# A change to a kernel

A Trainium2 kernel in raw Bass. Each change is traced through the code before it is run; then its result is given, and at the end why.

## The inputs

From the reference program:

~~~python
D_MODEL = 1024
BATCH = 1
SEQ = 512
DEPTH = 1
HEAD_DIM = 64
N_ATTN_HEADS = 8
N_KV_GROUPS = 2
HEADS_PER_GROUP = N_ATTN_HEADS // N_KV_GROUPS
ATTN_WIDTH = N_ATTN_HEADS * HEAD_DIM
CONV_WIDTH = D_MODEL - ATTN_WIDTH
KV_WIDTH = N_KV_GROUPS * HEAD_DIM
N_BRANCH = 3
CMP_BLOCK = 32
CMP_STRIDE = 16
CMP_HIDDEN = 4 * HEAD_DIM
SEL_BLOCK = 64
SEL_TOPK = 16
WINDOW = 512
Q_BLOCK = 128
CONV_K = 3
D_FF = 4 * D_MODEL
IN_WIDTH = ATTN_WIDTH + 6 * KV_WIDTH + N_BRANCH * N_ATTN_HEADS + 3 * CONV_WIDTH
EPS = 1e-6
NEG = -1e30
FORCE_BONUS = 1e4
CHUNK = 64
N_MOD = 6
M_HEADS = 4
M_QK_DIM = 128
M_V_DIM = 256
M_QK_WIDTH = M_HEADS * M_QK_DIM
M_V_WIDTH = M_HEADS * M_V_DIM
CONV_WIDTH_2 = 4
A_HEADS = 8
Q_LORA = 384
KV_LORA = 256
QK_NOPE = 128
QK_ROPE = 64
V_HEAD = 128
A_V_WIDTH = A_HEADS * V_HEAD
ROPE_THETA = 10000.0
N_BRANCHES = 2
IN_SIZES = (M_QK_WIDTH, M_QK_WIDTH, M_V_WIDTH, M_V_WIDTH, M_HEADS, M_HEADS,
            Q_LORA, KV_LORA, QK_ROPE, N_BRANCHES * D_MODEL)
def setup_inputs(seed=0):
    out = dict(first_inputs(seed))
    for name, value in second_inputs(seed + 1).items():
        if name != "x":
            out[name + "_2"] = value
    return out
def setup_inputs(seed=0):
    import zlib
    import numpy as np
    out = dict(_drawn_inputs(seed))
    spreads = {}
    factors = {'g_q': 7.37,
     'g_k': 8.0,
     'b_cmp1': 8.0,
     'b_cmp2': 7.417,
     'g_out': 3.832,
     'g_ffn_norm': 3.667,
     'mod_b_2': 4.92,
     'norm1_g_2': 8.0,
     'conv_w_2': 2.841,
     'conv_b_2': 200.0,
     'igate_b_2': 200.0,
     'fgate_b_2': 7.639,
     'q_norm_g_2': 8.0,
     'kv_norm_g_2': 8.0,
     'w_uq_2': 4.741,
     'norm2_g_2': 7.352,
     'b_group_2': 7.872,
     'b_router_2': 26.764,
     'final_norm_g_2': 21.048}
    for name, (base, spread) in spreads.items():
        noise = np.random.default_rng([zlib.crc32(name.encode()), seed]).standard_normal(out[name].shape)
        drawn = base * np.exp(spread * noise) if base else spread * noise
        out[name] = __import__('jax').numpy.asarray(drawn.astype(out[name].dtype))
    for name, factor in factors.items():
        out[name] = (out[name] * factor).astype(out[name].dtype)
    return out
~~~

## The kernel

This version passes the check below. Parts that the changes do not touch are left out, as marked.

~~~python
from contextlib import ExitStack
import concourse.bass as bass
import numpy as np
from concourse import mybir
F32 = mybir.dt.float32
F32R = mybir.dt.float32r
I32 = mybir.dt.int32
ALU = mybir.AluOpType
ACT = mybir.ActivationFunctionType
AX = mybir.AxisListType
P = 128
T = 512
D = 1024
NT = T // P
# ... lines 15 to 34 left out
AH = 8
# ... lines 36 to 46 left out
def mixer_pieces():
    return ([("om", j) for j in range(2)] + [("qk", j) for j in range(4)] + [("om", j) for j in (2, 3)] + [("vm", j) for j in range(4)]
            + [("c3", j) for j in range(3)]
            + [(n, j) for j in range(4) for n in ("gm", "bm")]
            + [("qn", 0), ("qn", 1), ("qr",), ("va",), ("kn",)]
# ... lines 52 to 76 left out
TAB2 = columns([("cos", NT * 32), ("sin", NT * 32), ("causal", T), ("chunk", T)])
CON = columns([("ident", P), ("tri", P), ("one", 1), ("mhalf", 1)])
BIAS = columns([("alibi", NH * T), ("cmpb", NT * NH * 32), ("cmpm", NT * 32)])
# ... lines 80 to 82 left out
def plan_groups():
# ... lines 84 to 95 left out
    for n in range(12):
        g += [(w, i, "v") for w, i in CMP_STEPS.get(4 * n - CMP_LAG, ())]
        i, k = divmod(n, 6)
# ... lines 99 to 118 left out
    g += [("h2", i, "va"[i // NT]) for i in range(2 * NT)]
# ... lines 120 to 125 left out
    g += [("cum", 0, "v")]
    g += [("crow", h, "v") for h in range(MH)]
    g += [("vm", t, "a") for t in range(8)]
    for i in range(6):
        g += [("c3", i, "a")]
        if i in (2, 3, 5):
            g += [("yT", {2: 0, 3: 2, 5: 4}[i] + n, "v") for n in range(2)]
    g += [("gm", 0, "a"), ("yT", 6, "v"), ("yT", 7, "v"), ("gm", 1, "a")]
    for j in range(4):
        if j:
            g += [("gm", 2 * j + f, "a") for f in range(2)]
        g += [("bm", 2 * j + f, "v") for f in range(2)]
    g += [("cT2", f, "v") for f in range(5)]
    g += [("qn", h, "a") for h in range(AH)]
    g += [("krT", 0, "v")]
    g += [("qr", t, "v") for t in range(NT)]
    g += [("va", i, "a") for i in range(6)]
    g += [("qrT", t, "v") for t in range(NT)]
    g += [("kn", h, "a") for h in range(AH)]
    g += [("va", i, "a") for i in (6, 7)]
    g += [("yaT", i, "v") for i in range(6)]
    g += [("ga", 0, "a"), ("yaT", 6, "v"), ("yaT", 7, "v"), ("ga", 1, "a")]
    for j in range(4):
        if j:
            g += [("ga", 2 * j + f, "a") for f in range(2)]
        g += [("ba", 2 * j + f, "v") for f in range(2)]
    g += [("g1r", i, "a") for i in range(2)]
    g += [("g2r", i, "a") for i in range(2)]
    g += [("wout", i, "v") for i in range(8)]
    g += [("xT", n, "v" if n in (5, 7) else "a") for n in range(2 * NT)]
    g += [("gr", 0, "v"), ("grT", 0, "v")]
    g += [("cnt", 0, "v"), ("rank", 0, "v"), ("pstart", 0, "v"), ("slots", 0, "v")]
    return g
GROUPS = plan_groups()
GIDX = {(w, i): n for n, (w, i, _) in enumerate(GROUPS)}
GRING = 3
ATTENTION_BANKS = ("qr", "down", "om", "vm", "wout")
def bank_plan():
    where, before, last, ring = [], [], {}, 0
# ... lines 165 to 170 stand in the diff
        where.append(b)
        before.append(last.get(b))
        last[b] = n
    return where, before
WHERE, BEFORE = bank_plan()
def last_groups():
    out = {}
    for p in first_pieces() + ffn_pieces() + [("mod", m) for m in range(MOD_PIECES)] + mixer_pieces():
        k = p[0]
        if k in ("kcvc", "ksvs", "kwvw"):
            out[p] = GIDX[k, 1]
        elif k == "q":
            out[p] = GIDX[p, 1]
        elif k == "cmp":
            out[p] = GIDX["cmp1", 2 * p[1] + p[2]]
        elif k in ("hc", "cg", "bg"):
            out[p] = GIDX[k, 2 * p[1] + 1]
        elif k == "wo":
            out[p] = GIDX[k, 4 * p[1] + 3]
        elif k == "mod":
            out[p] = GIDX[p]
        elif k in ("om", "vm", "wout"):
            half, part = divmod(p[1], 2)
            out[p] = GIDX[k, 4 * half + (NT - 1 if part else 0)]
        elif k == "down":
            half, part = divmod(p[2], 2)
            out[p] = GIDX[k, (p[1] * 2 + half) * 4 + (NT - 1 if part else 0)]
        elif k in ("c3", "gm", "bm", "ga", "ba"):
            out[p] = GIDX[k, 2 * p[1] + 1]
        elif k == "qk":
            out[p] = GIDX[k, 2 * p[1] + 1]
        elif k == "qn":
            out[p] = GIDX[k, 4 * p[1] + 3]
        elif k in ("qr", "kn", "va"):
            out[p] = GIDX[k, 3 if k == "qr" else 7]
        else:
            out[p] = GIDX[k, 2 * (4 * p[1] + p[2]) + 1]
    return out
LAST = last_groups()
# ... lines 210 to 212 left out
def build(nc, x, wp, par_d, con_d, smw_d, bias_d, par2_d, smw2_d, tab2_d, tab3_d, wexp, out):
    with ExitStack() as ctx:
        def sb(name, n, dt=F32):
            return ctx.enter_context(nc.sbuf_tensor(name, [P, n], dt))
        sems = {}
        def S(name):
            if name not in sems:
                sems[name] = ctx.enter_context(nc.semaphore(name))
            return sems[name]
# ... lines 222 to 227 left out
        with ExitStack() as early:
            third = early.enter_context(nc.sbuf_tensor("third", [P, 2 * PIECE], F32R))
            early.enter_context(nc.sbuf_tensor("below_keys", [P, 12416 - 2 * PIECE], F32))
            keys = early.enter_context(nc.sbuf_tensor("keys", [P, 4096], F32R))
        with ExitStack() as late:
            late.enter_context(nc.sbuf_tensor("below_route", [P, 13824], F32))
            route = late.enter_context(nc.sbuf_tensor("route", [P, 258], F32R))
        arena = sb("arena", 18560)
        with ExitStack() as dense:
            def part(name, n, dt=F32R):
                return dense.enter_context(nc.sbuf_tensor(name, [P, n], dt))
            wh, wl = part("wh", 2 * PIECE), part("wl", 2 * PIECE)
            Hh, Hl = part("Hh", KT * T), part("Hl", KT * T)
            Yh, Yl = part("Yh", KT * T), part("Yl", KT * T)
# ... lines 242 to 359 left out
        qn = AR(4096, 4096).rearrange("p (h n) -> p h n", h=AH)
        qrT = AR(8192, 2048).rearrange("p (c n) -> p c n", c=4)
        krT = AR(10240, 512)
        chunk = AR(10752, 512)
# ... lines 364 to 367 left out
        kn = AR(11264, 4096).rearrange("p (h n) -> p h n", h=AH)
        SP3 = AR(15360, 1024).rearrange("p (r n) -> p r n", r=2)
# ... lines 370 to 372 left out
        va = Xv
# ... lines 374 to 378 left out
        xn_rows = nc.dram_tensor("xn_rows", (T, D), F32).ap()
        y_rows = nc.dram_tensor("y_rows", (2 * T * 2, D // 2), F32).ap()
# ... lines 381 to 428 left out
        def half_rows(v):
            return slice(BS * (v // 2), BS * (v // 2) + BS)
# ... lines 431 to 436 left out
        G = [ctx.enter_context(nc.psum_tensor(f"G{i}", [P, 512], F32)) for i in range(GRING)]
        SA = [ctx.enter_context(nc.psum_tensor(f"SA{i}", [P, 512], F32)) for i in range(2)]
        PB = [ctx.enter_context(nc.psum_tensor(f"PB{i}", [P, 512], F32)) for i in range(2)]
        OB = ctx.enter_context(nc.psum_tensor("OB", [P, 512], F32))
        BANKS = G + SA + PB
        TABLES = dict(smw=16, bias=32, second_tables=64, causal=80, cos=96, chunk=112, tab3=128, final_g=144)
        SPL = {p: n for n, p in enumerate(split_pieces())}
        ORDER = all_pieces()
        def wait_group(eng, what, i):
            eng.wait_ge(S("group_filled"), GIDX[what, i] + 1)
            return BANKS[WHERE[GIDX[what, i]]]
        def free_group(ins, what, i):
            ins.then_inc(S("bank_freed_" + GROUPS[GIDX[what, i]][2]), 1)
        def wait_freed(eng, what, i):
            e, n = freed_count(GIDX[what, i])
            eng.wait_ge(S("bank_freed_" + e), n)
        def wait_used(eng, p):
            eng.wait_ge(S("group_filled"), LAST[p] + 1)
        VECTOR_LOWS = (5, 7)
        THIRD = 5
        def split_pair(s):
            if s == THIRD:
                return third[:, 0:PIECE], third[:, PIECE:2 * PIECE]
            a = ((s + (s > THIRD)) % 2) * PIECE
            return wh[:, a:a + PIECE], wl[:, a:a + PIECE]
        def held_until(s):
            return None if s == THIRD else s - 3 if THIRD < s <= THIRD + 2 else s - 2
        def raw_slot(p):
            if p[0] == "mod":
                n, slot = p[1], mraw[:, (p[1] % 2) * PIECE:(p[1] % 2 + 1) * PIECE]
                return slot, S(f"mod_loaded{n % 2}"), n // 2 + 1
            n = SPL[p]
            return raw[:, (n % 2) * PIECE:(n % 2 + 1) * PIECE], S(f"raw_loaded{n % 2}"), n // 2 + 1
        def wait_raw(eng, p):
            slot, loaded, count = raw_slot(p)
            eng.wait_ge(loaded, 16 * count)
            return slot
        units = [(ty, q, h) for ty in range(2) for q in range(NT) for h in range(NH)]
        munits = [(h, q) for h in range(MH) for q in range(NT)]
# ... lines 476 to 481 stand in the diff
            return a.unsqueeze(3).to_broadcast([P, NT, NEG_, EG])
        XT = [G[0], G[1]]
        GU, AB = [G[2], SA[0]], [SA[1], PB[0]]
        YB = [PB[1], OB]
        TILE_BANKS = {1: SA, 2: [G[0], G[1]]}
        def xg_count(b):
            return 16 * (b // AHEAD) + 16
        def slot_count(b):
            return 16 * (b // NSLOT) + 16
        def over_slot(v):
            s = (NE - WS + v) % NSLOT
            return s, 16 * len(range(s, NE, NSLOT))
        def SPsq(f):
            return AR(10368 + 512 * (f if f < 3 else 1), 512)
        block = ctx.enter_context(nc.Block())
        @block.sync
        def _(sp):
            def expert_gu(b):
                sp.dma_start(wgu[b % NSLOT], wexp[b, :, 0:2 * PIECE]).then_inc(S(f"gu_loaded{b % NSLOT}"), 16)
            def expert_dn(b):
                sp.dma_start(wdn[b % NSLOT], wexp[b, :, 2 * PIECE:WE]).then_inc(S(f"down_loaded{b % NSLOT}"), 16)
            def x_tile(t):
                sp.dma_start(Xv[:, t:t + 1, :], x.rearrange("(t p) n -> p t n", p=P)[:, t:t + 1, :]).then_inc(S(f"tile_loaded{t}"), 16)
            sp.dma_start(con[:, :], con_d).then_inc(S("con_loaded"), 16)
            x_tile(0)
            x_tile(1)
            sp.dma_start(par[:, :], par_d).then_inc(S("par_loaded"), 16)
            x_tile(2)
            x_tile(3)
            for n, p in enumerate(ORDER):
                if p[0] == "mod":
                    if p[1] == 0:
                        sp.wait_ge(S("ss_attn"), 1)
                        wait_group(sp, "wo", 0)
                    if p[1] >= 2:
                        sp.wait_ge(S("mod_summed"), p[1] - 1)
                elif SPL[p] >= 2:
                    sp.wait_ge(S("low_split"), SPL[p] - 1)
                if p == ("ga", 2):
                    sp.wait_ge(S("scores_ready"), A0 + len(aunits))
                    sp.wait_ge(S("score_biased"), A0 + len(aunits))
# ... lines 523 to 545 left out
                if p == ("va",):
                    wait_group(sp, "krT", 0)
                    wait_group(sp, "cT2", 4)
                    sp.dma_start(chunk, tab2_d[:, 768:1280]).then_inc(S("tables_loaded"), 16)
                if p == ("wout", 0):
                    sp.wait_ge(S("values_summed"), A0 + len(aunits))
# ... lines 552 to 609 left out
            for t in range(NT):
                sp.wait_ge(S("out_ready"), t + 1)
                parts = [slice(0, 512), slice(512, D)] if t == NT - 1 else [slice(0, D)]
# ... lines 613 to 617 left out
        def _(pool):
# ... lines 619 to 623 left out
            def low(p):
# ... lines 625 to 628 left out
                for q in range(4):
                    part = slice(q * (PIECE // 4), (q + 1) * (PIECE // 4))
# ... lines 631 to 687 left out
            for t in range(NT):
# ... lines 689 to 691 left out
                for q in ((0, 1), (2,), (3,), ())[t]:
                    part = slice(q * (PIECE // 4), (q + 1) * (PIECE // 4))
# ... lines 694 to 719 left out
            def gather(v, index):
                pool.indirect_dma_start(xg(v), None, xn_rows, bass.IndirectOffsetOnAxis(ap=index, axis=0),
                                        bounds_check=T - 1, oob_is_err=False).then_inc(S(f"xg_loaded{v}"), 16)
            def scatter(u, index):
                pool.indirect_dma_start(y_rows, bass.IndirectOffsetOnAxis(ap=index, axis=0), yb[:, u, :], None,
                                        bounds_check=4 * T - 1, oob_is_err=False).then_inc(S(f"y_stored{u}"), 16)
# ... lines 726 to 759 left out
        def _(act):
# ... lines 761 to 782 left out
            def tile_high(i):
                t, half = divmod(i, 2)
# ... lines 785 to 843 left out
            def unit(u):
                act.wait_ge(S("score_biased"), u + 1)
                ty, q, h = units[u]
                nk = (q + 1) * P
                act.activation(SP[:, u % 2, 0:nk], SP[:, u % 2, 0:nk], ACT.Exp, scale=-1.0, bias=nmax[:, u % 2:u % 2 + 1],
# ... lines 849 to 979 left out
            def munit(u):
                h, q = munits[u]
                nk = (q + 1) * P
                act.wait_ge(S("decay_biased"), u + 1)
                act.activation(Eb[:, u % 2, 0:nk], Eb[:, u % 2, 0:nk], ACT.Exp, scale=-1.0, bias=nm[:, u:u + 1]).then_inc(S("decay_ready"), 1)
# ... lines 985 to 988 left out
            for t in range(len(munits) + 3):
# ... lines 990 to 997 left out
                if t % 3 == 2 and t < 18:
                    i = t // 3
                    j, tp = divmod(i, 2)
# ... lines 1001 to 1010 left out
                s += 1
                for f in range(2):
                    i = 2 * j + f
                    b = wait_group(act, "gm", i)
                    if i >= 2:
                        wait_freed(act, "bm", i - 2)
                    free_group(act.activation(tg[:, f, :], b[:, :], ACT.Tanh, scale=0.5), "gm", i)
                    if i == 0:
                        mixed_high(6)
                        mixed_high(7)
                high(s)
                s += 1
                if j == 0:
                    latent_squares()
            for f in range(5):
                b = wait_group(act, "cT2", f)
                act.activation(Ch[:, f, :], b[:, :], ACT.Copy, scale=cols(par, PAR2, "g_cq")[:, f:f + 1] if f < 3 else cols(par, PAR2, "g_ckv")[:, f - 3:f - 2]).then_inc(S("cT2_high"), 1)
            for j in range(2):
                high(s)
                s += 1
                for h in range(4 * j, 4 * j + 4):
                    b = wait_group(act, "qn", h)
                    free_group(act.activation(qn[:, h, :], b[:, :], ACT.Copy), "qn", h)
            high(s)
            s += 1
            def value_rows(i):
                b = wait_group(act, "va", i)
                free_group(act.activation(va[:, i // 2, (i % 2) * 512:(i % 2 + 1) * 512], b[:, :], ACT.Copy), "va", i)
            high(s)
            s += 1
            for i in range(6):
                value_rows(i)
            for h in range(AH):
                b = wait_group(act, "kn", h)
                free_group(act.activation(kn[:, h, :], b[:, :], ACT.Copy), "kn", h)
            for i in range(6, 8):
                value_rows(i)
            def aunit(u):
                q, h = aunits[u]
                nk = (q + 1) * P
# ... lines 1051 to 1058 stand in the diff
                if t == 8:
                    high(s)
# ... lines 1061 to 1068 stand in the diff
                for f in range(2):
                    i = 2 * j + f
                    b = wait_group(act, "ga", i)
                    if i >= 2:
                        wait_freed(act, "ba", i - 2)
                    free_group(act.activation(tga[:, f, :], b[:, :], ACT.Tanh, scale=0.5), "ga", i)
                    if i == 0:
                        attended_high(3)
                high(s)
                s += 1
            for f in range(KT):
                act.wait_ge(S("merged_done"), f + 1)
                act.activation(Hhv[:, f, :], merged[:, f, :], ACT.Copy).then_inc(S("merged_high"), 1)
            for i in range(2):
                b = wait_group(act, "g1r", i)
                free_group(act.activation(g1row[:, i * 512:(i + 1) * 512], b[:, :], ACT.Copy, scale=0.5), "g1r", i)
            for i in range(2):
                b = wait_group(act, "g2r", i)
                r = slice(BS * i, BS * i + BS)
                free_group(act.activation(g2row[r, :], b[r, :], ACT.Copy, scale=0.5), "g2r", i)
            while s < len(sp_list):
                high(s)
                s += 1
            def turned(n):
                t, half = divmod(n, 2)
                b = wait_group(act, "xT", n)
                free_group(act.activation(xT[:, 4 * half:4 * half + 4, t * P:(t + 1) * P], b[:, :].rearrange("p (f n) -> p f n", f=4), ACT.Copy), "xT", n)
            wait_freed(act, "wout", 5)
            for t in range(2):
                act.activation(xn[:, t, :], Xv[:, t, :], ACT.Square, accum_out=ss2[:, t:t + 1])
            for n in range(5):
                turned(n)
            act.activation(xn[:, 2, :], Xv[:, 2, :], ACT.Square, accum_out=ss2[:, 2:3]).then_inc(S("ss_x"), 1)
            turned(6)
            act.wait_ge(S("rstd_x"), 6)
            for t in range(NT):
                act.activation(xn[:, t, :], Xv[:, t, :], ACT.Copy, scale=rstd2[:, t:t + 1]).then_inc(S("rows_normed"), 1)
            act.wait_ge(S("group_shifted"), 1)
            act.activation(gex, gsh, ACT.Exp).then_inc(S("group_exp"), 1)
# ... lines 1108 to 1143 left out
        def _(dve):
# ... lines 1145 to 1159 left out
            def low(s):
# ... lines 1161 to 1164 left out
                for q in range(4):
                    part = slice(q * (PIECE // 4), (q + 1) * (PIECE // 4))
# ... lines 1167 to 1179 left out
            def tile_low(t):
                for i in (2 * t, 2 * t + 1):
                    dve.wait_ge(S("h0_high"), i + 1)
                    fs, ts = slice(4 * (i % 2), 4 * (i % 2) + 4), slice(t * P, (t + 1) * P)
# ... lines 1184 to 1203 left out
            for c4 in range(4):
                b = wait_group(dve, "cT", c4)
                for half in range(2):
                    r = slice(64 * half, 64 * half + 64)
# ... lines 1208 to 1357 left out
            def biased(u):
                ty, q, h = units[u]
                nk = (q + 1) * P
                dve.wait_ge(S("scores_ready"), u + 1)
                if u >= 2:
                    dve.wait_ge(S("probs_transposed"), u - 1)
                dve.tensor_tensor_reduce(SP[:, u % 2, 0:nk], SA[u % 2][:, 0:nk], alibi[:, h, T - nk:T], -1.0, 3e38,
                                         ALU.add, ALU.min, nmax[:, u % 2:u % 2 + 1]).then_inc(S("score_biased"), 1)
            def copied(u):
                ty, q, h = units[u]
                nk = (q + 1) * P
# ... lines 1369 to 1371 left out
                dve.tensor_copy(PTs[:, u % 2, 0:nk], PB[u % 2][:, 0:nk]).then_inc(S("pt_copied"), 1)
            def weighted(v):
                ty, q = divmod(v, NT)
# ... lines 1375 to 1390 left out
            def conv_group(g):
                i, k = divmod(g, 6)
# ... lines 1393 to 1396 left out
                if k < 4:
# ... lines 1398 to 1402 left out
                    own(dve.scalar_tensor_tensor(conv[:, f, 1:T], ctmp_u[:, 0:T - 1], cwt[:, f, 1:2], conv[:, f, 1:T], ALU.mult, ALU.add))
                    own(dve.scalar_tensor_tensor(conv[:, f, 2:T], ctmp_u[:, 0:T - 2], cwt[:, f, 0:1], conv[:, f, 2:T], ALU.mult, ALU.add))
# ... lines 1405 to 1515 left out
            def half_low(half, t):
                dve.wait_ge(S("h2_high"), NT * half + t + 1)
                fs, ts = slice(4 * half, 4 * half + 4), slice(t * P, (t + 1) * P)
# ... lines 1519 to 1582 left out
            def mdecay(u):
                h, q = munits[u]
                nk = (q + 1) * P
                own(dve.tensor_tensor_reduce(Eb[:, u % 2, 0:nk], crow[:, h, 0:nk], causal[:, T - nk:T], -1.0, 3e38,
                                             ALU.add, ALU.min, nm[:, u:u + 1]))
                dve.tensor_scalar(nm[:, u:u + 1], nm[:, u:u + 1], 0.0, None, ALU.min).then_inc(S("decay_biased"), 1)
            def mscore(u):
                h, q = munits[u]
                nk = (q + 1) * P
                dve.wait_ge(S("scores_ready"), M0 + u + 1)
# ... lines 1593 to 1595 left out
                dve.tensor_tensor_reduce(SP2[:, u % 2, 0:nk], SA[u % 2][:, 0:nk], Eb[:, u % 2, 0:nk], MSCALE, 0.0,
                                         ALU.mult, ALU.add, den[:, u:u + 1]).then_inc(S("score_biased"), 1)
                dve.wait_ge(S("score_biased"), M0 + u + 1)
# ... lines 1599 to 1602 left out
            def mcopied(u):
                h, q = munits[u]
                nk = (q + 1) * P
# ... lines 1606 to 1608 left out
                dve.tensor_copy(PT2[:, u % 2, 0:nk], PB[u % 2][:, 0:nk]).then_inc(S("pt_copied"), 1)
# ... lines 1610 to 1641 left out
                        ins = dve.tensor_scalar(c3[:, t, CQ:CQ + CKV], c3[:, t, CQ:CQ + CKV], rsc[:, 4 + t:5 + t], None, ALU.mult)
                    ins.then_inc(S("kr_normed"), 1)
            for f in range(5):
                b = wait_group(dve, "cT2", f)
                dve.wait_ge(S("cT2_high"), f + 1)
                sc = cols(par, PAR2, "g_cq")[:, f:f + 1] if f < 3 else cols(par, PAR2, "g_ckv")[:, f - 3:f - 2]
                free_group(dve.scalar_tensor_tensor(Cl[:, f, :], b[:, :], sc, Ch[:, f, :].bitcast(F32), ALU.mult, ALU.subtract), "cT2", f)
            dve.wait_ge(S("tables_loaded"), TABLES["cos"])
            def rope(dst1, dst2, x1, x2, cs, sn, t1, t2):
                own(dve.tensor_tensor(t1, x1, cs, ALU.mult))
                own(dve.tensor_tensor(t2, x2, sn, ALU.mult))
                own(dve.tensor_tensor(dst1, t1, t2, ALU.subtract))
                own(dve.tensor_tensor(t1, x1, sn, ALU.mult))
                own(dve.tensor_tensor(t2, x2, cs, ALU.mult))
                return dve.tensor_tensor(dst2, t1, t2, ALU.add)
            tk = ropet.rearrange("p (r t n) -> p r t n", r=2, t=NT)
            kx = c3[:, :, CQ + CKV:CQ + CKV + 64]
            own(rope(kr2[:, :, 0, 0:32], kr2[:, :, 0, 32:64], kx[:, :, 0:32], kx[:, :, 32:64], cosT, sinT, tk[:, 0], tk[:, 1]))
            dve.tensor_copy(kr2[:, :, 1, :], kr2[:, :, 0, :]).then_inc(S("kr_turned"), 1)
            b = wait_group(dve, "krT", 0)
            free_group(dve.tensor_copy(krT, b[:, :]), "krT", 0)
            rt = ya.rearrange("p (r h n) -> p r h n", r=4, h=8)
            for t in range(NT):
                b = wait_group(dve, "qr", t)
                bx = b[:, :].rearrange("p (h n) -> p h n", h=8)
                dst = qrr[:, t, :].rearrange("p (h n) -> p h n", h=8)
                cs = cosT[:, t:t + 1, :].to_broadcast([P, 8, 32])
                sn = sinT[:, t:t + 1, :].to_broadcast([P, 8, 32])
                if t:
                    wait_freed(dve, "qr", t - 1)
                ins = rope(dst[:, :, 0:32], dst[:, :, 32:64], bx[:, :, 0:32], bx[:, :, 32:64], cs, sn, rt[:, 0], rt[:, 1])
                free_group(ins, "qr", t)
            for t in range(NT):
                b = wait_group(dve, "qrT", t)
                free_group(dve.tensor_copy(qrT[:, :, t * P:(t + 1) * P], b[:, :].rearrange("p (c n) -> p c n", c=4)), "qrT", t)
            dve.wait_ge(S("tables_loaded"), TABLES["chunk"])
            def abiased(u):
                q, h = aunits[u]
                nk = (q + 1) * P
# ... lines 1681 to 1687 stand in the diff
                nk = (q + 1) * P
                dve.wait_ge(S("probs_transposed"), A0 + u + 1)
                if u >= 2:
                    dve.wait_ge(S("values_summed"), A0 + u - 1)
                dve.tensor_copy(PT3[:, u % 2, 0:nk], PB[u % 2][:, 0:nk]).then_inc(S("pt_copied"), 1)
            def aout(u):
                q, h = aunits[u]
# ... lines 1695 to 1712 stand in the diff
                                                 Yhv[:, 4 * i:4 * i + 4, q * P:(q + 1) * P].bitcast(F32), ALU.subtract), "yaT", 2 * q + i)
            def merged_low(f):
                dve.wait_ge(S("merged_high"), f + 1)
                dve.tensor_tensor(Hlv[:, f, :], merged[:, f, :], Hhv[:, f, :].bitcast(F32), ALU.subtract).then_inc(S("merged_low"), 1)
            for i in range(8):
                if i == 6:
                    wait_group(dve, "ga", 7)
                    for f in range(6):
                        merged_low(f)
                b = wait_group(dve, "ba", i)
                wait_freed(dve, "ga", i)
                free_group(dve.scalar_tensor_tensor(tba[:, i % 2, :], tga[:, i % 2, :], 1.0, b[:, :], ALU.add, ALU.mult), "ba", i)
                wait_freed(dve, "ba", i)
                dve.tensor_tensor(merged[:, i, :], merged[:, i, :], tba[:, i % 2, :], ALU.add).then_inc(S("merged_done"), 1)
            for f in (6, 7):
                merged_low(f)
            def routing_tables():
                dve.wait_ge(S("tables_loaded"), TABLES["tab3"])
                dve.tensor_copy(tri_r, cols(con, CON, "tri"))
                dve.tensor_copy(one_r, one.to_broadcast([P, 2]))
                dve.tensor_scalar(second[:, 0:4], cols(tab3, TAB3, "tok")[:, 0:4], -8.0 * T, None, ALU.add)
                dve.tensor_scalar(second[:, 4:8], cols(tab3, TAB3, "tok")[:, 4:8], -7.0 * T, None, ALU.add)
                dve.memset(half_of[0:BS, :], 16.0 * T)
                dve.memset(half_of[BS:P, :], 16.0 * T + 1)
                dve.memset(slot_i.bitcast(F32), float(T))
                dve.tensor_tensor(triex[0:32, :], cols(con, CON, "tri")[0:32, 0:32], ident[0:32, 0:32], ALU.subtract)
            wait_freed(dve, "g1r", 1)
            dve.wait_ge(S("x_back"), 16)
            for half in range(2):
                for t in range(NT):
                    i = 4 * half + t
                    b = wait_group(dve, "wout", i)
                    w = wtmp[:, i % 2, :]
                    own(dve.tensor_tensor(w, b[:, :], g1row[:, half * 512:(half + 1) * 512], ALU.mult))
                    xt = Xv[:, t, half * 512:(half + 1) * 512]
                    free_group(dve.tensor_tensor(xt, xt, w, ALU.add), "wout", i)
                if half == 0:
                    routing_tables()
            square_last(xn, ss2, "wout", 7)
# ... lines 1752 to 1765 left out
            for h, bank in enumerate((SA[0], b)):
                tt = slice(2 - 2 * h, 4 - 2 * h)
# ... lines 1768 to 1819 left out
            own(dve.tensor_scalar(slot_f[:, 0:NBLK + 2], b[:, 0:NBLK + 2], -7.0 * T, -float(T), ALU.is_ge, ALU.mult))
            dve.scalar_tensor_tensor(slot_i[:, 0:NBLK + 2], b[:, 0:NBLK + 2], 8.0 * T, slot_f[:, 0:NBLK + 2], ALU.add, ALU.add).then_inc(S("slot_idx_ready"), 1)
# ... lines 1822 to 1881 left out
            def final(t):
                dve.wait_ge(S("rstd_f"), t + 1)
                if t in TILE_BANKS:
                    for half in range(2):
                        part = slice(half * 512, (half + 1) * 512)
                        ins = dve.scalar_tensor_tensor(Xv[:, t, part], TILE_BANKS[t][half][:, :], rsf[:, t:t + 1], final_g[:, part], ALU.mult, ALU.mult)
                elif t == NT - 1:
                    for half in range(2):
                        part = slice(half * 512, (half + 1) * 512)
# ... lines 1891 to 1908 left out
        def _(pe):
# ... lines 1910 to 1932 left out
            def wide_rows(what, p, i0, part, act=None, ready=None, whole=False, before=None):
                h, l = act or (Hhv, Hlv)
                a, b = (w.rearrange("p (k n) -> p k n", n=512) for w in weights(p))
                for t in range(NT):
# ... lines 1937 to 1940 left out
                    elif whole:
# ... lines 1942 to 1987 left out
            def narrow_turned(what, src, n):
                wait_freed(pe, what, 0)
                bank = group(what + "T", 0)
# ... lines 1991 to 2080 left out
            def scores(u):
                ty, q, h = units[u]
                nk = (q + 1) * P
                if u < NH:
                    wait_freed(pe, "qT", h)
                if u >= 2:
                    pe.wait_ge(S("score_biased"), u - 1)
                pe.matmul(SA[u % 2][:, 0:nk], qs(h)[:, q * P:(q + 1) * P], kTh[:, 2 * ty + h // 4, 0:nk], start=True, stop=False)
                pe.matmul(SA[u % 2][:, 0:nk], qs(h)[:, q * P:(q + 1) * P], kTl[:, 2 * ty + h // 4, 0:nk], start=False, stop=True)\
                  .then_inc(S("scores_ready"), 1)
# ... lines 2091 to 2109 left out
            def conv_quarter(t):
                nonlocal bank
                g, part = divmod(t, 4)
                i, k6 = divmod(g, 6)
# ... lines 2114 to 2183 left out
            def between(t):
                for n in ((), (3,), (4, 5), (6, 7))[t]:
                    tile_turned(*divmod(n, NT))
# ... lines 2187 to 2241 left out
            def mscores(u):
                h, q = munits[u]
                nk = (q + 1) * P
                pe.wait_ge(S("score_biased"), M0 + u - 1)
                pe.matmul(SA[u % 2][:, 0:nk], qkT[:, h, q * P:(q + 1) * P], qkT[:, MH + h, 0:nk], start=True, stop=True).then_inc(S("scores_ready"), 1)
            def mturned(u):
                h, q = munits[u]
                pe.wait_ge(S("score_biased"), M0 + u + 1)
# ... lines 2250 to 2264 left out
            def c3_third(t):
                nonlocal bank
                i, part = divmod(t, 3)
                j, tp = divmod(i, 2)
# ... lines 2269 to 2302 left out
                if j:
                    features("gm", ("gm", j), 2 * j)
                features("bm", ("bm", j), 2 * j, act=(Yhv, Ylv), source=None if j else "yT")
            pe.wait_ge(S("kr_normed"), 1)
            for f in range(5):
                transposes("cT2", f, [c3[:, t, f * P:(f + 1) * P] for t in range(NT)])
            wait_freed(pe, "cT2", 4)
            for j in range(2):
                features("qn", ("qn", j), 4 * j, ng=4, act=(Ch, Cl), kts=range(3), ncols=512)
            pe.wait_ge(S("kr_turned"), 1)
            transposes("krT", 0, [kr2[:, t].rearrange("p u n -> p (u n)") for t in range(NT)])
            def rope_rows(t, w):
                bank = group("qr", t)
                for k in range(3):
                    ins = split3(bank[:, :], (Ch[:, k, t * P:(t + 1) * P], Cl[:, k, t * P:(t + 1) * P]), (w[0][:, k, :], w[1][:, k, :]), k == 0, k == 2)
                filled(ins)
            def value_rows(i, w):
                t, half = divmod(i, 2)
                cols_ = slice(half * 512, (half + 1) * 512)
                bank = group("va", i)
                for k in range(2):
                    ins = split3(bank[:, :], (Ch[:, 3 + k, t * P:(t + 1) * P], Cl[:, 3 + k, t * P:(t + 1) * P]),
                                 (w[0][:, k, cols_], w[1][:, k, cols_]), k == 0, k == 1)
                filled(ins)
            wr = [w[:, 0:1536].rearrange("p (k n) -> p k n", n=512) for w in weights(("qr",))]
            for t in range(NT):
                rope_rows(t, wr)
            wv = [w.rearrange("p (k n) -> p k n", n=1024) for w in weights(("va",))]
            for i in range(6):
                value_rows(i, wv)
            for t in range(NT):
                wait_freed(pe, "qr", t)
                transposes("qrT", t, [qrr[:, t, c * P:(c + 1) * P] for c in range(4)])
            features("kn", ("kn",), 0, ng=8, act=(Ch, Cl), kts=range(3, 5), ncols=1024)
            for i in (6, 7):
                value_rows(i, wv)
            wait_freed(pe, "kn", 7)
            wait_freed(pe, "qrT", 3)
            wait_freed(pe, "krT", 0)
# ... lines 2342 to 2351 stand in the diff
                pe.wait_ge(S("pt_copied"), A0 + u - 1)
                for k in range(q + 1):
                    ins = pe.transpose(PB[u % 2][:, k * P:(k + 1) * P], SP3[:, u % 2, k * P:(k + 1) * P], ident)
                ins.then_inc(S("probs_transposed"), 1)
            def avalues(u):
                q, h = aunits[u]
                pe.wait_ge(S("pt_copied"), A0 + u + 1)
                if u == 0:
                    wait_freed(pe, "va", 7)
                if u:
                    pe.wait_ge(S("a_out"), u)
                for k in range(q + 1):
# ... lines 2364 to 2381 stand in the diff
            one_feature("ga", ("ga", 0), 0, 0, range(4, KT))
            attended_turned(3)
            one_feature("ga", ("ga", 0), 1, 1)
            wait_freed(pe, "yaT", 7)
            for j in range(4):
                if j:
                    features("ga", ("ga", j), 2 * j)
                features("ba", ("ba", j), 2 * j, act=(Yhv, Ylv))
            for i in range(2):
                bank = group("g1r", i)
                for k in range(4):
                    ins = pe.matmul(bank[:, k * P:(k + 1) * P], modv[:, 2, 4 * i + k:4 * i + k + 1].to_broadcast([P, P]), ident, start=True, stop=True)
                filled(ins)
            for i in range(2):
                bank = group("g2r", i)
                for k in range(4):
                    ins = pe.matmul(bank[:, k * P:(k + 1) * P], modv[:, 5, 4 * i + k:4 * i + k + 1].to_broadcast([P, P]), ident, start=True, stop=True)
                filled(ins)
            for j in range(4):
                pe.wait_ge(S("merged_low"), KT if j % 2 else KT // 2)
                wide_rows("wout", ("wout", j), 4 * (j // 2), j % 2)
            def token_turned(t):
                for half in range(2):
                    transposes("xT", 2 * t + half, [Xv[:, t, (4 * half + f) * P:(4 * half + f + 1) * P] for f in range(4)])
            for t in range(NT):
                wait_freed(pe, "wout", 4 + t)
                token_turned(t)
            for n in (5, 6, 7):
                wait_freed(pe, "xT", n)
            bank = group("gr", 0)
            for k in range(KT):
                for j in range(2):
                    ins = pe.matmul(bank[64 * j:64 * j + 36, 0:256], wgr[:, k, :], xT[:, k, 256 * j:256 * j + 256], start=k == 0, stop=k == KT - 1)
            filled(ins)
            wait_freed(pe, "gr", 0)
            bank = group("grT", 0)
            for t in range(NT):
                r = slice(64 * (t // 2), 64 * (t // 2) + 36)
                dst = (bank, SA[0])[t // 2]
                ins = pe.transpose(dst[:, t * 36:(t + 1) * 36], gr_rows[r, (t % 2) * P:(t % 2 + 1) * P], ident[r, r])
            filled(ins)
            def hold(n):
                for _ in range(n):
                    pe.matmul(SA[1][:, 0:256], ident, con[:, 0:256], start=True, stop=True)
# ... lines 2426 to 2533 left out
            for t, banks in TILE_BANKS.items():
                for half in range(2):
                    pe.matmul(banks[half][:, :], ident, Xv[:, t, half * 512:(half + 1) * 512], start=True, stop=False)
            for n, (t, banks) in enumerate(TILE_BANKS.items()):
                pe.wait_ge(S(f"first_picked{t}"), 16)
                for half in range(2):
                    pe.matmul(banks[half][:, :], weight_diag[:, n, 0, :], r12[:, t, 0, half * 512:(half + 1) * 512], start=False, stop=False)
                pe.wait_ge(S(f"tile_loaded{t}"), 32)
                for half in range(2):
                    ins = pe.matmul(banks[half][:, :], weight_diag[:, n, 1, :], r12[:, t, 1, half * 512:(half + 1) * 512], start=False, stop=True)
# ... lines 2544 to 2547 left out
def _col(v):
    return v.reshape(-1, P).T
# ... lines 2550 to 2553 left out
def _piece(inp, p):
# ... lines 2555 to 2560 left out
    if k in ("wo", "down", "om", "vm", "wout"):
        m = {"wo": inp["w_o"][0], "down": inp["w_down"][0][p[1] * D:(p[1] + 1) * D], "om": w2[:, 2048:3072], "vm": w2[:, 1024:2048],
             "wout": inp["w_out_2"][0]}[k]
        half, part = divmod(p[-1], 2)
# ... lines 2565 to 2587 left out
    if k == "qn":
# ... lines 2589 to 2591 left out
    return _kxn((ukv[:, :, :P] if k == "kn" else ukv[:, :, P:]).reshape(CKV, 1024))
# ... lines 2593 to 2606 left out
def _constants():
    p, j = np.arange(P)[:, None], np.arange(T)[None]
    con = [np.eye(P), np.triu(np.ones((P, P))), np.ones((P, 1)), np.full((P, 1), -0.5)]
    slope = np.power(np.float32(2.0), np.float32(-8.0) * np.arange(1, NH + 1, dtype=np.float32) / NH).astype(np.float32)
    dist = (p + (T - P) - j).astype(np.float32)
    alibi = np.where(dist[:, None] >= 0, -slope[None, :, None] * dist[:, None], NEG)
    tok = np.arange(T).reshape(NT, P).T
# ... lines 2614 to 2617 left out
    ang = np.arange(T, dtype=np.float32)[:, None] * inv[None]
    tab2 = [f(ang).reshape(NT, P, 32).transpose(1, 0, 2).reshape(P, -1) for f in (np.cos, np.sin)]
    j = j - (T - P)
# ... lines 2621 to 2623 left out
_OUTS = [((1, T, D), "float32")]
def kernel(**inputs):
# ... lines 2626 to 2631 left out
    tab3 = np.concatenate([_rows(np.arange(32, 0, -1)), _rows(np.arange(NBLK)), _rows(BS * np.arange(8) + 1),
                           np.arange(T).reshape(NT, P).T, np.arange(T).reshape(NT, P).T, _rows(np.arange(BS)),
# ... lines 2634 to 2649 left out
    out = nc.dram_tensor("out_0_dram", (T, D), F32, kind="ExternalOutput").ap()
# ... lines 2651 to 2653 left out
~~~

## The check

Each version is built for the chip and then run in the instruction-level simulator with its race detector on. The run must end, and the outputs must be finite and agree with the reference within bounds. A version can fail by a data race, a semaphore race, a deadlock, NaN or inf, wrong values, a read of memory that it has not written, or a refusal by the build. The simulator fills memory that was never written with NaN and refuses most reads of bytes that still belong to an earlier tile.

## Change 1, to the kernel above

~~~diff
--- before.py
+++ after.py
@@ -165,6 +165,8 @@
     for n, (what, i, _) in enumerate(GROUPS):
         if what in ATTENTION_BANKS:
             b = GRING + i % 4
+        elif what == "yaT" and i < 6:
+            b = GRING - 1
         else:
             b = ring % GRING
             ring += 1
@@ -476,6 +478,7 @@
         aunits = [(q, h) for q in range(NT) for h in range(AH)]
         MIXED_AT = {9: (0, 1), 12: (2, 3), 17: (4, 5)}
         M0, A0 = len(units), len(units) + len(munits)
+        SB = (SA, G[0:2])
         MSCALE = 0.25 * 128 ** -0.5
         ASCALE = 192 ** -0.5
         def bc4(a):
@@ -1051,8 +1054,8 @@
                 act.wait_ge(S("score_biased"), A0 + u + 1)
                 act.activation(SP3[:, u % 2, 0:nk], SP3[:, u % 2, 0:nk], ACT.Exp, scale=-1.0, bias=nmax2[:, u % 2:u % 2 + 1],
                                accum_out=rsum2[:, (q % 2) * 8 + h:(q % 2) * 8 + h + 1]).then_inc(S("probs_ready"), 1)
-            def attended_high(q):
-                for i in range(2):
+            def attended_high(q, halves=range(2)):
+                for i in halves:
                     b = wait_group(act, "yaT", 2 * q + i)
                     act.activation(Yhv[:, 4 * i:4 * i + 4, q * P:(q + 1) * P], b[:, :].rearrange("p (f n) -> p f n", f=4), ACT.Copy).then_inc(S("yaT_high"), 1)
             for t in range(len(aunits) + 4):
@@ -1061,8 +1064,8 @@
                     s += 1
                 if t < len(aunits):
                     aunit(t)
-                if t >= 11 and (t - 11) % 8 == 0 and t < len(aunits):
-                    attended_high((t - 11) // 8)
+                if t >= 11 and (t - 11) % 8 in (0, 2) and t < len(aunits):
+                    attended_high((t - 11) // 8, [(t - 11) % 8 // 2])
             for j in range(4):
                 high(s)
                 s += 1
@@ -1681,7 +1684,7 @@
                 dve.wait_ge(S("scores_ready"), A0 + u + 1)
                 if u >= 2:
                     dve.wait_ge(S("probs_transposed"), A0 + u - 1)
-                dve.tensor_tensor_reduce(SP3[:, u % 2, 0:nk], SA[u % 2][:, 0:nk], chunk[:, T - nk:T], -ASCALE, 3e38,
+                dve.tensor_tensor_reduce(SP3[:, u % 2, 0:nk], SB[u // 2 % 2][u % 2][:, 0:nk], chunk[:, T - nk:T], -ASCALE, 3e38,
                                          ALU.add, ALU.min, nmax2[:, u % 2:u % 2 + 1]).then_inc(S("score_biased"), 1)
             def acopied(u):
                 q, h = aunits[u]
@@ -1695,18 +1698,18 @@
                 j = (q % 2) * 8 + h
                 dve.wait_ge(S("values_summed"), A0 + u + 1)
                 own(dve.reciprocal(rinv[:, j:j + 1], rsum2[:, j:j + 1]))
-                if h == 0 and q:
-                    wait_group(dve, "yaT", 2 * q - 1)
+                if h % 4 == 0 and q:
+                    wait_group(dve, "yaT", 2 * q - 2 + h // 4)
                 dve.tensor_scalar(ya[:, h * P:(h + 1) * P], OB[:, 0:P], rinv[:, j:j + 1], None, ALU.mult).then_inc(S("a_out"), 1)
-            for t in range(len(aunits) + 5):
+            for t in range(len(aunits) + 6):
                 if 0 <= t - 3 < len(aunits):
                     aout(t - 3)
                 if t < len(aunits):
                     abiased(t)
                 if 0 <= t - 1 < len(aunits):
                     acopied(t - 1)
-                if t >= 11 and (t - 11) % 8 < 2:
-                    q, i = divmod(t - 11, 8)
+                if t >= 11 and (t - 11) % 8 in (0, 2):
+                    q, i = (t - 11) // 8, (t - 11) % 8 // 2
                     b = wait_group(dve, "yaT", 2 * q + i)
                     dve.wait_ge(S("yaT_high"), 2 * q + i + 1)
                     free_group(dve.tensor_tensor(Ylv[:, 4 * i:4 * i + 4, q * P:(q + 1) * P], b[:, :].rearrange("p (f n) -> p f n", f=4),
@@ -2342,10 +2345,15 @@
             def ascores(u):
                 q, h = aunits[u]
                 nk = (q + 1) * P
-                r = slice(64 * (h % 2), 64 * (h % 2) + 64)
-                pe.wait_ge(S("score_biased"), A0 + u - 1)
-                pe.matmul(SA[u % 2][:, 0:nk], qn[:, h, q * P:(q + 1) * P], kn[:, h, 0:nk], start=True, stop=False)
-                pe.matmul(SA[u % 2][:, 0:nk], qrT[r, h // 2, q * P:(q + 1) * P], krT[r, 0:nk], start=False, stop=True).then_inc(S("scores_ready"), 1)
+                banks = SB[u // 2 % 2]
+                if u == 2:
+                    wait_freed(pe, "va", 7)
+                pe.wait_ge(S("score_biased"), A0 + max(u - 2, 0))
+                for n in range(2):
+                    pe.matmul(banks[n][:, 0:nk], qn[:, h + n, q * P:(q + 1) * P], kn[:, h + n, 0:nk], start=True, stop=False)
+                for n in range(2):
+                    r = slice(64 * n, 64 * n + 64)
+                    pe.matmul(banks[n][:, 0:nk], qrT[r, h // 2, q * P:(q + 1) * P], krT[r, 0:nk], start=False, stop=True).then_inc(S("scores_ready"), 1)
             def aturned(u):
                 q, h = aunits[u]
                 pe.wait_ge(S("probs_ready"), M0 + u + 1)
@@ -2364,18 +2372,19 @@
                     ins = pe.matmul(OB[:, 0:P], PT3[:, u % 2, k * P:(k + 1) * P], va[:, k, h * P:(h + 1) * P],
                                     start=k == 0, stop=k == q)
                 ins.then_inc(S("values_summed"), 1)
-            def attended_turned(q):
+            def attended_turned(q, halves=range(2)):
                 pe.wait_ge(S("a_out"), 8 * q + 8)
-                for i in range(2):
+                for i in halves:
                     transposes("yaT", 2 * q + i, [ya[:, (4 * i + f) * P:(4 * i + f + 1) * P] for f in range(4)])
             for t in range(len(aunits) + 2):
-                if t < len(aunits):
+                if t < len(aunits) and t % 2 == 0:
                     ascores(t)
                 if 0 <= t - 1 < len(aunits):
                     aturned(t - 1)
-                if t >= 10 and (t - 10) % 8 == 0:
-                    attended_turned((t - 10) // 8)
+                if t >= 10 and (t - 10) % 8 in (0, 2):
+                    attended_turned((t - 10) // 8, [(t - 10) % 8 // 2])
                 if t == len(aunits) + 1:
+                    pe.wait_ge(S("score_biased"), A0 + len(aunits))
                     one_feature("ga", ("ga", 0), 0, 0, range(4))
                 if 0 <= t - 2 < len(aunits):
                     avalues(t - 2)
~~~

### Trace

1. Hunks in order.
- `bank_plan`: yaT 0..5 move to bank 2 (G[2]) and no longer advance `ring`.
- `SB = (SA, G[0:2])`: two pairs of score banks.
- Act `attended_high(q, halves)`: one half at residue 0, the other at residue 2 of (t-11)%8.
- DVE `abiased`: reads `SB[u // 2 % 2][u % 2]`.
- DVE `aout`: waits on yaT per half of `ya`. The loop grows to 38 trips, and the low parts of yaT run at residues 0 and 2.
- PE `ascores`: two heads per call, a `va` 7 wait at u=2, and a looser `score_biased` wait.
- PE `attended_turned`: split into halves at t = 10, 12, 18, 20, 26, 28. `ascores` runs on even t only. A new `score_biased` wait precedes ga 0.

2. Does the bank plan shift later groups? Six yaT groups leave the ring, and 6 % 3 = 0, so `ring % GRING` is unchanged for yaT 6, yaT 7, ga and all later groups. The last ring groups before ga 0 are kn 7, va 6 and va 7 (qr sits in `ATTENTION_BANKS`), one in each of G[0..2]. `before.append(last.get(b))` then gives yaT 0 the last of these in G[2], yaT 1 gets yaT 0, and so on to yaT 5. The body of `group` is left out; it is taken to wait on BEFORE, as the plan is built to serve. `GROUPS` order is untouched, so `GIDX` and the freed counts keep their meaning.

3. Are G[0] and G[1] free when scores first enter them? The first such call is `ascores(2)`, which has `wait_freed(pe, "va", 7)`. The act engine frees kn 7, va 6, va 7 in that order, ahead of its attention loop, and all are "a" groups. The count for va 7 therefore includes the others. Act reaches those frees without needing any attention score, so the wait cannot close a cycle.

4. Score bank reuse. Call u fills units u and u+1.
- u=0: SA, waits `score_biased` >= A0, so every munit has read SA. The qr groups that used SA were waited on by the qrT loop.
- u=2: G[0:2], waits A0+0, plus step 3.
- u=4: SA again, waits A0+2, so units 0 and 1 are read.
- u=12: SA, waits A0+10, so unit 9 is read; its predecessors there are 8 and 9.
- u=30: 30//2%2 = 1, so G[0:2], waits A0+28; its predecessors are 26 and 27.

The general need is that u-3 be read, which is count u-2, and `max(u - 2, 0)` is that count. DVE reads unit 12 at SB[0][0] and unit 31 at SB[1][1], matching the writer.

5. Operands of the pair. h is even, so units u and u+1 share q and nk. Head h+n uses `qn[:, h + n]` and `kn[:, h + n]`. Its rope half is rows 64n..64n+63 of `qrT[r, h // 2]`, and (h+1)//2 equals h//2. The two accumulations are open together, but in different banks; the Trainium skill's PSUM page makes a first matmul clear bits only in its own bank, so neither start hurts the other. The two 64-row tiles also write different banks, which avoids the row-tile conflict. Each bank's closing matmul increments `scores_ready` once, n=0 first, and matmuls complete in program order. The wait for A0+u+1 thus means unit u.

6. Could early scores overrun SP3? `abiased` still waits `probs_transposed` >= A0+u-1, so unit u-2 has been transposed before its slot is overwritten. That also covers nmax2, because the transpose follows the exponential. PB and `pt_copied` are untouched.

7. yaT hand-offs, q=0. PE t=10: `attended_turned(0, [0])` waits a_out >= 8, which is `aout(7)` in DVE t=10. That needs `avalues(7)` in PE t=9, already issued. DVE t=11: `aout(8)` waits on group yaT 0 and on `avalues(8)`, both from PE t=10. `abiased(11)` needs the pair from `ascores(10)`, already issued. Act t=11 runs `aunit(11)` after that, then `attended_high(0, [0])`, raising yaT_high to 1. DVE then subtracts and frees yaT 0.

PE t=12: yaT 1 waits for yaT 0 freed, which comes at the end of DVE t=11. Does DVE t=11 need anything from PE t=12? `acopied(10)` needs `aturned(10)`, in PE t=11. No cycle. DVE t=13 takes yaT 1 with yaT_high >= 2, given by act t=13. The act wait before it is for `abiased(13)`, which precedes the yaT branch in the DVE trip.

8. Is `ya` overwritten before the later half is transposed? yaT 1 reads columns 512..1023, written by h 4..7. Their next writer is `aout(12)`: h=4, q=1, waiting on yaT 2-2+1 = 1. `aout(8)` waits on yaT 0 for columns 0..511. Last case: `aout(24)` waits on yaT 4 (PE t=26) in DVE t=27, and `aout(28)` waits on yaT 5 (PE t=28) in DVE t=31. Both producers are issued earlier than the values those trips need.

9. Loop ends. Act handles t = 11, 13, 19, 21, 27, 29, so six halves; `t < len(aunits)` drops 35, and `attended_high(3)` keeps its default of both halves. DVE runs to t=37, giving q=3 at t=35 and t=37; with the old range of 37 trips t=37 would be missing, but the range is 38. yaT_high counts 7 and 8 follow the six. PE stops at t=33, so the loop never issues yaT 6; the later call does. `free_group` order stays yaT 0..7 on DVE.

10. ga 0 against scores still being read. At PE t=33 ga 0 may open in G[0] or G[1], where BEFORE says only kn or va. Pair 30/31 lives there. `pe.wait_ge(S("score_biased"), A0 + len(aunits))` stands before `one_feature`, so both reads are complete. yaT 6, yaT 7 and ga 1 follow on PE. Whichever of these falls on G[2] has yaT 5 as BEFORE. That wait is satisfiable: `abiased(31)` in DVE t=31 needs `ascores(30)` and `aturned(29)`, both issued by PE t=30, and yaT 5 is freed in DVE t=29.

11. DMA side. The `("ga", 2)` waits want `scores_ready` and `score_biased` at A0+32; totals remain one increment per unit, so both are reached and still mean all units. Lines 523 to 545 are left out; any partial count there would keep its per-unit meaning.

12. Two readers of one yaT bank: act copies first, and DVE reads only after `yaT_high`, so G[2] is not shared in time; PE's next write follows the DVE free, which is behind both. Score reads by DVE sit in other banks than the transposes.

13. Weighing. No count or bank disagrees. The riskiest access is the opening of ga 0 over G[0:2], which the bank plan does not know scores use; the added `score_biased` wait for A0+32 closes it, and `wait_freed(pe, "va", 7)` at u=2 closes the entry. What remains uncertain lies in the omitted helper bodies. The forecast is a pass.

Verdict before the run: it passes the check (chance of passing: 88 in 100).

### Result

The version passed the check. It also gave the right result on a Trainium2 chip.

## Why change 1 passed

A near version deadlocked:

~~~text
DeadlockException: Deadlock detected!
simulate(): machine quiescent with 27 timeline(s) still parked — deadlock:
  core 0 I-1180: parked on SemWait { wait: SyncWait { sync_type: semaphore, id: 161, ant_name: Some("high_split"), wait_mode: sem_ge_imm, wait_value: Some(81), wait_reg: None }, receive_overhead_ns: 8 }
  core 0 I-12520: parked on SemWait { wait: SyncWait { sync_type: semaphore, id: 115, ant_name: Some("bank_freed_v"), wait_mode: sem_ge_imm, wait_value: Some(177), wait_reg: None }, receive_overhead_ns: 29 }
[cut]
~~~

From that version to this one (the hunks that bear on the fault; 3 others are left out):

~~~diff
--- before.py
+++ after.py
@@ -1699,8 +1699,8 @@
                 dve.wait_ge(S("values_summed"), A0 + u + 1)
                 own(dve.reciprocal(rinv[:, j:j + 1], rsum2[:, j:j + 1]))
-                if h == 0 and q:
-                    wait_group(dve, "yaT", 2 * q - 1)
+                if h % 4 == 0 and q:
+                    wait_group(dve, "yaT", 2 * q - 2 + h // 4)
                 dve.tensor_scalar(ya[:, h * P:(h + 1) * P], OB[:, 0:P], rinv[:, j:j + 1], None, ALU.mult).then_inc(S("a_out"), 1)
-            for t in range(len(aunits) + 5):
+            for t in range(len(aunits) + 6):
                 if 0 <= t - 3 < len(aunits):
                     aout(t - 3)
@@ -2373,7 +2373,7 @@
                                     start=k == 0, stop=k == q)
                 ins.then_inc(S("values_summed"), 1)
-            def attended_turned(q):
+            def attended_turned(q, halves=range(2)):
                 pe.wait_ge(S("a_out"), 8 * q + 8)
-                for i in range(2):
+                for i in halves:
                     transposes("yaT", 2 * q + i, [ya[:, (4 * i + f) * P:(4 * i + f + 1) * P] for f in range(4)])
             for t in range(len(aunits) + 2):
@@ -2382,6 +2382,6 @@
                 if 0 <= t - 1 < len(aunits):
                     aturned(t - 1)
-                if t >= 10 and (t - 10) % 8 == 0:
-                    attended_turned((t - 10) // 8)
+                if t >= 10 and (t - 10) % 8 in (0, 2):
+                    attended_turned((t - 10) // 8, [(t - 10) % 8 // 2])
                 if t == len(aunits) + 1:
                     pe.wait_ge(S("score_biased"), A0 + len(aunits))
~~~

The risk is the single bank for six groups: `elif what == "yaT" and i < 6:` puts yaT 0 to 5 in G[2], so yaT 1 cannot be written until DVE frees yaT 0.

In the near version `attended_turned` looped over both halves at PE t=10. Its second transpose group needs yaT 0 freed, which happens at the end of DVE t=11. That trip opens with `aout(8)`, which waits for `values_summed` of unit 8. PE issues `avalues(8)` after `attended_turned` in the same trip, so the two park on each other. The near line `wait_group(dve, "yaT", 2 * q - 1)` closes a second cycle: it asks for yaT 1 before yaT 0 is freed. The message's `bank_freed_v` wait for 177 is likely PE's wait on yaT 0. It does not name the group, and the `group` body is left out.

Here `(t - 10) % 8 in (0, 2)` issues yaT 1 at PE t=12, after `avalues(8)`, and `2 * q - 2 + h // 4` makes `aout(8)` ask only for yaT 0. DVE t=11 can then finish and free the bank.

The rule comes from the code: a producer must not wait for a release that stands behind its own later instructions.

The trace in hindsight. Step 7 decided it: it put yaT 1 at PE t=12 and the release of yaT 0 at the end of DVE t=11, and found that DVE t=11 needs nothing later than PE t=11. Step 8 checked the matching `aout` waits. Step 13 ranked the opening of ga 0 as riskiest, while the near version broke at the yaT hand-off that step 7 had closed. Step 2 took the left-out body of `group` to wait on BEFORE, and step 11 left lines 523 to 545 unseen; the pass shows that neither made a fault in the simulator, though it does not show those lines, and the correct chip result is separate evidence.

To carry over. When groups that used to rotate over several banks are moved into one, check, for each second group, that the release of the first does not stand behind a wait on the second or on work that the producer issues after it.
